# A change to a kernel

A Trainium2 kernel in raw Bass. Each change is traced through the code before it is run; then its result is given, and at the end why.

## The inputs

From the reference program:

~~~python
D_MODEL = 1024
BATCH = 1
SEQ = 256
DEPTH = 2
DEC_BATCH = 8
DEC_SEQ = 1
PAST_LEN = 2048
PAGE_SIZE = 128
GDN_HEADS = 4
GDN_DK = 128
GDN_DV = 128
GDN_CONV = 4
MLA_HEADS = 8
MLA_Q_LORA = 256
MLA_KV_LORA = 128
MLA_NOPE = 64
MLA_ROPE = 32
MLA_VDIM = 64
ROPE_BASE = 10000.0
ATTN_BLOCK = 128
ML_HEADS = 4
ML_DK = 64
ML_DV = 128
CHUNK = 64
D_FF = 2816
FFN_CONV = 3
NORM_EPS = 1e-6
GDN_QK = GDN_HEADS * GDN_DK
GDN_V = GDN_HEADS * GDN_DV
GDN_QKV = 2 * GDN_QK + GDN_V
MLA_QHEAD = MLA_NOPE + MLA_ROPE
MLA_V = MLA_HEADS * MLA_VDIM
MLA_SCALE = MLA_QHEAD ** -0.5
ML_QK = ML_HEADS * ML_DK
ML_V = ML_HEADS * ML_DV
ML_QKV = 2 * ML_QK + ML_V
IN_SIZES = (GDN_QKV, GDN_HEADS, GDN_HEADS, GDN_V, MLA_Q_LORA, MLA_KV_LORA, MLA_ROPE, ML_QKV, ML_HEADS, ML_HEADS, ML_V, 3 * D_MODEL)
IN_WIDTH = sum(IN_SIZES)
kernel_name = 'hybrid_gdn_mla_mlstm_convffn_step'
~~~

The reference program's inputs, by name, type and shape:

~~~text
x_prompt: float32 [1, 256, 1024]
x_sample: float32 [8, 1, 1024]
cache_kv_latent: float32 [2, 160, 128, 128]
cache_k_rope: float32 [2, 160, 128, 32]
state_gdn_conv: float32 [2, 8, 3, 1536]
state_gdn_S: float32 [2, 8, 4, 128, 128]
state_mlstm_C: float32 [2, 8, 4, 64, 128]
state_mlstm_n: float32 [2, 8, 4, 64]
state_mlstm_m: float32 [2, 8, 4]
state_ffn_conv: float32 [2, 8, 2, 2816]
page_table: int32 [8, 16]
norm1_g: float32 [2, 1024]
w_in: float32 [2, 1024, 7088]
gdn_conv_w: float32 [2, 4, 1536]
gdn_A_log: float32 [2, 4]
gdn_dt_bias: float32 [2, 4]
gdn_norm_g: float32 [2, 128]
mla_q_norm_g: float32 [2, 256]
mla_w_uq: float32 [2, 256, 768]
mla_kv_norm_g: float32 [2, 128]
mla_w_uk: float32 [2, 128, 512]
mla_w_uv: float32 [2, 128, 512]
ml_b_i: float32 [2, 4]
ml_b_f: float32 [2, 4]
ml_norm_g: float32 [2, 128]
w_branch_a: float32 [2, 512, 1024]
w_branch_b: float32 [2, 512, 1024]
w_branch_c: float32 [2, 512, 1024]
w_out: float32 [2, 1024, 1024]
norm2_g: float32 [2, 1024]
ffn_w_up: float32 [2, 1024, 5632]
ffn_conv_w: float32 [2, 3, 2816]
ffn_conv_b: float32 [2, 2816]
ffn_w_down: float32 [2, 2816, 1024]
final_norm_g: float32 [1024]
~~~

## The kernel

This version passes the check below. Parts that the changes do not touch are left out, as marked.

~~~python
from contextlib import ExitStack
import numpy as np
import concourse.bass as bass
from concourse import mybir
F32 = mybir.dt.float32
I32 = mybir.dt.int32
U32 = mybir.dt.uint32
ALU = mybir.AluOpType
ACT = mybir.ActivationFunctionType
AX_X = mybir.AxisListType.X
P = 128
D, KT = 1024, 8
L = 2
TP, NB = 256, 8
# ... lines 15 to 18 left out
FFC = 22
# ... lines 20 to 22 left out
NR = 16
# ... lines 24 to 28 left out
SLOTS = 8
N_IN = 33
UNITS = N_IN + 24 + 12 + 8 + 2 * FFC + FFC
C_ID, C_ONE, C_INC, C_LVL = 0, 128, 256, 384
# ... lines 33 to 44 left out
GATE, BRANCH = 2 * N_IN, 2 * N_IN + 6
# ... lines 46 to 59 left out
EARLY = early_products()
PIECES = [e for e in EARLY for _ in e[2]]
LAST_PIECE = [k + 1 == len(PIECES) or PIECES[k + 1] != e for k, e in enumerate(PIECES)]
STREAM = [2, 3, 4, 5, 0, 1, *range(6, 34)] + [h for e in EARLY for h in e[2]] + [h for n in range(8) for h in branch(n, 1)]
STREAM += list(range(GATE + 72, 2 * UNITS))
assert sorted(STREAM) == list(range(2 * UNITS))
ROWS_AT = STREAM.index(0) // 2
assert STREAM[2 * ROWS_AT:2 * ROWS_AT + 2] == [0, 1]
def schedule():
    s, piece = [], [0]
    def add(name, n=1, reader="A", first=0):
        s.extend((name, i, reader) for i in range(first, first + n))
    def half(n):
        for _ in range(n):
            name, i, _, reader = PIECES[piece[0]]
            if LAST_PIECE[piece[0]]:
                s.append((name, i, reader))
            piece[0] += 1
# ... lines 78 to 92 left out
        half(1)
    add("vn0"); half(1); add("s1"); add("o0"); add("ks", 1, "V"); half(1); add("vn1"); half(1); add("o1"); add("s2", 1, "V")
    add("bcM", 4, "V"); half(1); add("bcI", 4, "V"); half(1)
    add("mkT", 2); add("mvT", 2); add("sk", 1, "V"); add("mqk", 2, "V"); add("os", 1, "V"); half(2)
    add("mn0"); add("mc1"); half(2)
    add("out", 4, "V"); half(1); add("na"); add("out", 4, "V", 4); half(1)
    add("mn1"); add("mc2", 1, "V"); half(3)
    s.extend(("bcN", i, "V") for i in (2, 3, 4, 5, 1, 0)); half(2)
    add("mkvT"); add("mvvT", 1, "V"); half(2)
    add("mout", 4, "V"); half(1); add("mq"); add("md"); add("em", 1, "V"); add("mo"); half(3); add("nc", 1, "V"); half(1)
    add("uq", 8, "V"); add("bcK", 4, "V")
    add("uk", 4); add("uv", 2); add("ql")
# ... lines 105 to 135 stand in the diff
        mixed = name == "l2" or mixed and name != "wb"
        for e in ([first_page[name, i]] if (name, i) in first_page else []) + [(name, i)]:
            if e in bank_of:
                continue
            if e[0] == "lsum":
                held.discard(bank_of["ss", e[1]])
            first, n = (0, 8) if not mixed else (6, 2) if name in early else (0, 6)
            turn[n] = (turn[n] + 1) % n
            while first + turn[n] in held:
                turn[n] = (turn[n] + 1) % n
            b = first + turn[n]
            bank_of[e], before[e], user[b] = b, user.get(b), e
            if e[0] == "ss":
                held.add(b)
    return bank_of, before, user
BANK_OF, BEFORE, LAST_USER = turn_banks()
# ... lines 152 to 158 stand in the diff
    page_max=2, powers_turned=2, page_scored=6, ctx_added=2, page_sums=2, par_loaded=16, prow_loaded=64, packed=1, probs=2, probs_raw=2, qk_squares=1, q_nope=8, query_zeros=1,
    l2_root=1, na_root=1, query_blocks=1, row_e=1, row_ea=1,
    row_ln=1, row_m=1, row_m0=1, row_u=1, rows_act=1, rows_dve=1, s_decayed=8, s_loaded=16,
    sample_pads=1, window_zero=1, sconv=1, sconv_tanh=1, silu=13, st_ckv=16, st_conv=16, st_ffn=16,
    st_kr=16, st_m=16, st_pc=32, st_ps=16, st_sc=128, st_sn=32, st_sa=64, st_sb=64, scores_packed=2, solve_clear=1, v_diag=1, z_tanh=4,
)
class Region:
    def __init__(self, arena, at, end):
        self.arena, self.at, self.end = arena, at, end
    def take(self, n, p=P):
        a = self.at
# ... lines 170 to 175 left out
def build(nc, a):
    with ExitStack() as ctx:
        arena = ctx.enter_context(nc.sbuf_tensor("arena", [P, ARENA], F32))
# ... lines 179 to 184 left out
        ring = fix.take(SLOTS * 1024)
# ... lines 186 to 210 left out
        ident = const[:, C_ID:C_ID + 128]
# ... lines 212 to 239 left out
        to_rows = ident.rearrange("p (h n) -> p h n", h=4)
# ... lines 241 to 297 left out
        ss = r.take3(8, 384)
        lat = [arena[:, ml_at + 2048 * n:ml_at + 2048 * (n + 1)] for n in range(2)] + [r.take(2048) for _ in range(2)]
        paged_at = r.at
        r = Region(arena, s_at + 4096, ARENA)
        ltt = r.take(4096).rearrange("p (t i n) -> p t i n", t=2, i=4)
        ql_at = r.at
        r.take(288)
        ql_pad = arena[:, ql_at:ql_at + 256].rearrange("p (g s m) -> p g s m", g=2, s=4)
# ... lines 306 to 308 left out
        lat += [r.take(2048) for _ in range(4)]
# ... lines 310 to 314 left out
        ppt, cx = (arena[:, rot_at + 512 * i:rot_at + 512 * (i + 1)] for i in range(2))
# ... lines 316 to 327 left out
        w_landed = [sem(f"w_landed{i}") for i in range(SLOTS)]
        runs, landed, total = [], [], [0] * SLOTS
        for u in range(L * UNITS):
            i, j = STREAM[2 * (u % UNITS)], STREAM[2 * (u % UNITS) + 1]
            runs.append([(i, 0, 2)] if u and i % 2 == 0 and j == i + 1 else [(i, 0, 1), (j, 1, 1)])
            total[u % SLOTS] += 16 * len(runs[-1]) if u else 16
            landed.append(total[u % SLOTS])
        w_started, first_half = sem("w_started"), sem("first_half")
        out_ready = sem("out_ready")
        read_by = {"A": sem("read_by_scalar"), "V": sem("read_by_vector")}
# ... lines 338 to 351 left out
        NOUT = len(SCHED)
        def at(l, name, k):
            return signal[name], l * SIGNALS[name] + k
        def up(name, n=1):
            given[name] += n
            return signal[name], n
        def out(l, name, i=0):
            return out_ready, l * NOUT + WHERE[name, i] + 1
        def evac(l, name, i=0):
            reader, k = RANK[name, i]
            return read_by[reader], l * len(READS[reader]) + k + 1
        reads = {"A": 0, "V": 0}
        def read(name, i=0):
            reader, k = RANK[name, i]
            assert reads[reader] == k, (name, i, READS[reader][reads[reader]])
            reads[reader] += 1
            return read_by[reader], 1
        def bank(name, i=0):
            return banks[:, BANK_OF[name, i], :]
        roots, totals = cols[:, 0:3], bank("fd", 0)[:, 0:3]
        last_rms = [bank("fd", i)[:, 0:TT] for i in (1, 2)]
        def slot(j):
            k = 8 * (j % 4) + 4 * (j // 4)
            return slice(k, k + 4)
        def heads(ap, n):
            return ap.rearrange("p (h n) -> p h n", n=n)
        OWN = dict(act=400, dve=500, pool=120)
        def stepper(eng, which, l):
            count = [0]
            def link(ins):
                count[0] += 1
                ins.then_inc(own[which], 1)
                eng.wait_ge(own[which], l * OWN[which] + count[0])
            def close():
                assert count[0] < OWN[which]
                eng.sem_inc(own[which], OWN[which] - count[0])
            return link, close
        block = ctx.enter_context(nc.Block())
        @block.sync
        def _(sp):
# ... lines 392 to 397 stand in the diff
                if u == 1:
                    for i in range(2, 4):
# ... lines 400 to 405 stand in the diff
                        load_x(1)
                        continue
                    sp.dma_start(ring[:, slot + 512 * at_:slot + 512 * (at_ + n)],
                                 units[u // UNITS * UNITS + h // 2][:, 512 * (h % 2):512 * (h % 2 + n)]).then_inc(w_landed[u % SLOTS], 16)
            for k, n in ((0, 2), (2, 2), (4, 1)):
                sp.wait_ge(last_norm, k + n)
                sp.dma_start(a["y"][:, TT * k:TT * (k + n)], hn[:, k:k + n, :].rearrange("p k n -> p (k n)")).then_inc(y_out, 16)
            sp.wait_ge(y_out, 80)
        @block.tensor
        def _(pe):
            for l in range(L):
# ... lines 417 to 429 left out
                def in_order(name, i=0):
                    assert SCHED[order[0]][:2] == (name, i), (SCHED[order[0]], name, i)
                    order[0] += 1
                def claim(name, i=0, *operands):
                    in_order(name, i)
                    return open_bank(name, i, *operands)
                def weights(dst, rhs, k, start=True, stop=True, needs=()):
                    for j in range(k):
                        if j < len(needs) and needs[j]:
                            pe.wait_ge(*needs[j])
                        unit, part = divmod(l * UNITS * 8 + tile[0], 8)
                        slot = unit % SLOTS
# ... lines 442 to 453 left out
                def key_weights(b, rhs, start, stop):
                    for j in range(4):
                        unit, part = divmod(l * UNITS * 8 + tile[0], 8)
                        slot = unit % SLOTS
# ... lines 458 to 473 left out
                piece, early = [0], [None]
                def half(n):
                    for _ in range(n):
                        k = piece[0]
                        name, i, parts, _ = PIECES[k]
                        first = k == 0 or LAST_PIECE[k - 1]
                        if (name, i) == ("wa", 0):
                            pe.wait_ge(*evac(l, "bcN", 5))
                        if (name, i) == ("wc", 0):
                            pe.wait_ge(*evac(l, "bcK", 3))
                        if first:
                            early[0] = open_bank(name, i)
                        rhs = oa if name == "wa" else oc if name == "wc" else hn if first else hn[:, 4:8, :]
                        if (name, i) == ("pa", 1):
                            mm = key_weights(early[0], rhs, first, LAST_PIECE[k])
                        else:
                            mm = weights(early[0][:, 0:TT], rhs, 4, first, LAST_PIECE[k])
                        if LAST_PIECE[k]:
                            in_order(name, i)
                            mm.then_inc(out_ready, 1)
                        piece[0] += 1
                def total(name, k):
                    pe.wait_ge(*at(l, "norm_sum", k))
                    b = claim(name)
                    nc.tensor.matmul(b[:, 0:TT], ones, nsum, start=True, stop=True).then_inc(out_ready, 1)
                project("pq", 0, raw, needs=each("norm_raw", 0))
# ... lines 500 to 511 left out
                project("pq", 2, hn, needs=each("hidden_norm", 0))
# ... lines 513 to 524 left out
                for c_ in range(NCH):
                    for q, row in enumerate((R_G, R_B, R_KD, R_BEG, R_W, R_WK)):
                        mm = nc.tensor.transpose(b[:, (c_ * 6 + q) * 4:(c_ * 6 + q) * 4 + 4],
                                                 rows[0:4, row, c_ * P:(c_ + 1) * P], ident[0:4, 0:4])
                mm.then_inc(out_ready, 1)
                def spread(name, h, row, first=0, last=TT):
                    b = claim(name, h)
                    s = 32 * h
                    nc.tensor.matmul(b[:, 0:last - first], ident[s:s + 4, s + h:s + h + 1].to_broadcast((4, P)),
# ... lines 534 to 540 left out
                for i in range(8):
                    h, r_ = (i + 4) % 4, i < 4
                    mm = nc.tensor.matmul(b[32 * h:32 * h + 32, 0:TT], pick[:, 7 - r_:39 - r_], l2sq[:, h + 4 * r_, :],
# ... lines 544 to 546 left out
                def lengths(i):
                    b = claim("bcL", i)
                    s, r_ = 32 * (i % 4), i // 4
                    nc.tensor.matmul(b[:, 0:TT], ident[s:s + 2, s + r_:s + r_ + 1].to_broadcast((2, P)), l2row[s:s + 2],
# ... lines 551 to 560 left out
                for c_ in range(NCH):
                    b = claim("kT", c_, ("bcL", 7))
                    for h in range(NH):
                        mm = nc.tensor.transpose(b[:, h * P:(h + 1) * P], qkv[:, 4 + h, c_ * P:(c_ + 1) * P], ident)
                    mm.then_inc(out_ready, 1)
                for i in range(8):
                    c_, h = divmod(i, NH)
                    b = claim("aq", i, ("bcB", h), ("bcL", h))
                    nc.tensor.matmul(heads(b[:, 0:256], P), qkv[:, 4 + h, c_ * P:(c_ + 1) * P],
# ... lines 570 to 579 left out
                for c_ in range(NCH):
                    b = claim("vT", c_)
                    for h in range(NH):
                        mm = nc.tensor.transpose(b[:, h * P:(h + 1) * P], qkv[:, 8 + h, c_ * P:(c_ + 1) * P], ident)
# ... lines 584 to 620 left out
                nc.tensor.transpose(b[:, 0:P], kpad.rearrange("p h n -> p (h n)"), ident).then_inc(out_ready, 1)
                b = claim("vvT")
                plain()
                nc.tensor.transpose(b[:, 0:P], vpad.rearrange("p h n -> p (h n)"), ident)
# ... lines 625 to 667 left out
                for c_ in range(NCH):
                    b = claim("mkT", c_, ("pm", 3))
                    for t in range(2):
                        mm = nc.tensor.transpose(b[:, t * P:(t + 1) * P], mk[:, t, c_ * P:(c_ + 1) * P], ident)
                    mm.then_inc(out_ready, 1)
                for c_ in range(NCH):
                    b = claim("mvT", c_, ("pm", 7))
                    for h in range(NH):
                        mm = nc.tensor.transpose(b[:, h * P:(h + 1) * P], mv[:, h, c_ * P:(c_ + 1) * P], ident)
# ... lines 677 to 693 left out
                nc.tensor.matmul(heads(b[:, 0:NS], NB), vnew, vsel, start=True, stop=True).then_inc(out_ready, 1)
# ... lines 695 to 741 left out
                for i in (2, 3, 4, 5, 1, 0):
                    b = claim("bcN", i)
                    s, r_ = (32 * (i - 2), 0) if i >= 2 else (32 * (1 - i), 1)
                    nc.tensor.matmul(b[:, 0:TT], ident[s:s + 2, s + r_:s + r_ + 1].to_broadcast((2, P)), nrow[s:s + 2],
# ... lines 746 to 750 left out
                nc.tensor.transpose(b[0:64, 0:P], kwpad.rearrange("p t n -> p (t n)"), ident)
                nc.tensor.matmul(b[64:128, 0:P], kwpad.rearrange("p t n -> p (t n)"), ident, start=True, stop=True,
# ... lines 753 to 755 left out
                nc.tensor.transpose(b[0:64, 0:P], mvpad.rearrange("p t n -> p (t n)"), ident)
                nc.tensor.matmul(b[64:128, 0:P], mvpad.rearrange("p t n -> p (t n)"), ident, start=True, stop=True,
# ... lines 758 to 787 left out
                nc.tensor.matmul(heads(b[:, 0:NS], NB), mrows, to_rows[:, :, 0:NB], start=True, stop=True).then_inc(out_ready, 1)
# ... lines 789 to 802 left out
                for i in range(4):
                    b = claim("bcK", i)
                    s = 32 * i
                    nc.tensor.matmul(b[:, 0:TT], ident[s:s + 4, s + i:s + i + 1].to_broadcast((4, P)), crow[s:s + 4],
# ... lines 807 to 821 left out
                pe.wait_ge(*at(l, "key_copied", 2))
# ... lines 823 to 832 left out
                def values(g):
                    pe.wait_ge(*at(l, "probs", g + 1))
                    for k in range(3 * g, 3 * g + 3):
                        b = claim("ptT", k)
                        for i in range(4 * k, 4 * k + 4):
                            h, t = divmod(i, 3)
                            mm = nc.tensor.transpose(b[:, (i % 4) * P:(i % 4 + 1) * P], ss[:, h, t * P:(t + 1) * P], ident)
# ... lines 840 to 864 left out
                b = claim("ckB")
                for g in range(2):
                    mm = nc.tensor.matmul(b[0:32, g * P:(g + 1) * P],
                                          ckrep[:, 32 * g:32 * g + 32], ident,
                                          start=True, stop=True)
                mm.then_inc(out_ready, 1)
                def turned_lat(n):
                    return ltt[:, n % 2].rearrange("p i (q t) -> p (i q) t", t=P)
                def pages(n):
                    g, s_ = divmod(n, 4)
                    pe.wait_ge(*at(l, f"lat_in{n}", 32))
                    if s_ == 0:
# ... lines 877 to 894 stand in the diff
                        in_order("ss", g)
                        mm.then_inc(out_ready, 1)
                    else:
                        mm.then_inc(*up("page_scored"))
                def top(g):
                    pe.wait_ge(*at(l, "page_max", g + 1))
                    b = claim("mxT", g)
                    plain()
                    nc.tensor.transpose(b[0:1, 0:P], rmax[:, g:g + 1], ident).then_inc(out_ready, 1)
                    half(1)
                    b = claim("mxB", g, ("mxT", g))
                    nc.tensor.matmul(b[:, 0:1], mrow4, ones[0:1, 0:1],
                                     start=True, stop=True).then_inc(out_ready, 1)
                def turned(g):
# ... lines 909 to 912 left out
                    b = claim("lsum", g)
                    nc.tensor.matmul(b[:, 0:1], same, psum[:, g:g + 1], start=True, stop=True).then_inc(out_ready, 1)
                def context(g):
                    pe.wait_ge(*at(l, "powers_turned", g + 1))
                    b = claim("cx", g)
                    for s_ in range(4):
                        for q in range(4):
                            for i in range(4):
                                r_ = 4 * q + i
                                mm = nc.tensor.matmul(b[32 * i:32 * i + 32, s_ * P:(s_ + 1) * P],
                                                      ppt[:, q * P + 32 * i:q * P + 32 * i + 32],
                                                      lat[4 * g + s_][:, r_ * P:(r_ + 1) * P],
                                                      start=(q == 0), stop=(q == 3), skip_group_check=True)
                    mm.then_inc(out_ready, 1)
                def combine(g):
                    pe.wait_ge(*at(l, "ctx_added", g + 1))
                    b = claim("cmb", g)
                    for s_ in range(4):
                        mm = nc.tensor.matmul(b[:, s_ * 8:(s_ + 1) * 8], cx[:, s_ * P:(s_ + 1) * P], same[:, 8 * s_:8 * s_ + 8],
                                              start=True, stop=True)
                    mm.then_inc(out_ready, 1)
                for n in range(4):
# ... lines 935 to 949 stand in the diff
                turned(1)
                context(1)
                half(3)
                combine(1)
                half(len(PIECES) - piece[0])
                b = claim("ov", 0, ("cmb", 1))
                for h in range(MH):
                    t, s_ = divmod(h, 2)
                    mm = nc.tensor.matmul(b[64 * s_:64 * s_ + 64, t * NB:(t + 1) * NB], wuv[:, h * 64:(h + 1) * 64], ctxs[:, h, :],
                                          start=True, stop=True, skip_group_check=True)
                mm.then_inc(out_ready, 1)
# ... lines 961 to 964 left out
                project("fg", 0, raw, needs=each("norm_raw", 8))
                total("n2", 14)
                project("fu", 0, raw)
                for j in range(1, FFC):
                    project("fg", j, hn, needs=each("hidden_norm", 8) if j == 1 else ())
                    project("fu", j, hn)
                for n in range(8):
                    project("fd", n, hid, FFC, needs=[] if n else [at(l, "hidden", 1)] + [None] * (SB - 1) + [at(l, "hidden", 2)])
                assert order[0] == NOUT and tile[0] == UNITS * 8 and piece[0] == len(PIECES)
# ... lines 974 to 982 left out
            for b in last_rms:
                for i, s in enumerate(tokens[:2]):
                    nc.tensor.matmul(b[:, s], roots[:, i:i + 1].to_broadcast((P, P)), ident, start=True, stop=True, skip_group_check=True)
                nc.tensor.matmul(b[:, TP:TT], roots[96:128, 2:3].to_broadcast((32, P)), ident[96:128, P - NB:P],
                                 start=True, stop=True, skip_group_check=True).then_inc(last_spread, 1)
        @block.scalar
        def _(act):
# ... lines 990 to 1000 left out
            for k in range(KT):
                if k % 2 == 0:
                    act.wait_ge(x_in[k // 2], 16)
                A(qkv[:, k, :], x[:, k, :], ACT.Square).then_inc(*up("norm_square"))
            act.wait_ge(const_in, 16)
            preload()
            for l in range(L):
# ... lines 1008 to 1011 left out
                piece = [0]
                def half(n):
                    for _ in range(n):
                        name, i, _, reader = PIECES[piece[0]]
                        piece[0] += 1
                        if not LAST_PIECE[piece[0] - 1] or reader == "V":
                            continue
                        b = bank(name, i)
                        act.wait_ge(*out(l, name, i))
                        if name == "pm" and i < 2:
                            copy(mq[0:64, 2 * i, :], b[0:64, 0:TT])
                            last = copy(mq[64:128, 2 * i + 1, :], b[64:128, 0:TT])
                        elif name == "pm" and i < 4:
                            last = copy(mk[:, i - 2, :], b[:, 0:TT], 0.125)
                        elif name == "pm" and i < 8:
                            last = copy(mv[:, i - 4, :], b[:, 0:TT])
                        elif name == "pm":
                            last = A(mo[:, i - 8, :], b[:, 0:TT], ACT.Tanh, scale=0.5)
                        elif name == "pa" and i == 0:
                            last = copy(ckv, b[:, 0:TT])
                        elif name == "pa":
                            last = copy(cq[:, i - 2, :], b[:, 0:TT])
                        elif name == "ga":
                            last = A(mg[:, i, :], b[:, 0:TT], ACT.Tanh, scale=0.5)
                        else:
                            if name == "gb":
                                act.wait_ge(*at(l, "branch_c", i + 1))
                            last = A(gx[:, i, :], b[:, 0:TT], ACT.Tanh, scale=0.5)
                        last.then_inc(*read(name, i))
# ... lines 1041 to 1114 left out
                for c_ in range(NCH):
                    even, odd = slice(64 * c_, 64 * c_ + 32), slice(64 * c_ + 32, 64 * c_ + 64)
                    act.wait_ge(*out(l, "Y", 10 + c_))
                    copy(ym[odd, :, 0:32], heads(bank("Y", 10 + c_)[odd, 0:256], 32)).then_inc(*read("Y", 10 + c_))
# ... lines 1119 to 1125 left out
                for c_ in range(NCH):
                    act.wait_ge(*out(l, "Y", 12 + c_))
                    copy(ym[64:128, 4 * c_:4 * c_ + 4, :], heads(bank("Y", 12 + c_)[64:128, 0:256], 64)).then_inc(*read("Y", 12 + c_))
# ... lines 1129 to 1134 left out
                copy(vn, heads(bank("vn0"), P)).then_inc(*read("vn0"))
                half(1)
                act.wait_ge(*out(l, "s1"))
                copy(s1, heads(bank("s1"), P)).then_inc(*read("s1"))
                act.wait_ge(*out(l, "o0"))
                copy(oa[:, :, 0:P], heads(bank("o0"), P)).then_inc(*read("o0"))
                half(1)
                act.wait_ge(*out(l, "vn1"))
                copy(vn, heads(bank("vn1"), P), -1.0).then_inc(*read("vn1"))
                half(1)
                act.wait_ge(*out(l, "o1"))
                copy(oa[:, :, P:TP], heads(bank("o1"), P)).then_inc(*read("o1"))
# ... lines 1147 to 1154 left out
                for c_ in range(NCH):
                    act.wait_ge(*out(l, "mvT", c_))
                    copy(vt[:, 4 * c_:4 * c_ + 4, 0:P], heads(bank("mvT", c_), P)).then_inc(*read("mvT", c_))
# ... lines 1158 to 1161 left out
                copy(oc[:, :, 0:P], heads(bank("mn0"), P)).then_inc(*read("mn0"))
# ... lines 1163 to 1177 left out
                copy(oc[:, :, P:TP], heads(bank("mn1"), P)).then_inc(*read("mn1"))
# ... lines 1179 to 1189 left out
                copy(oc[:, :, TP:TT], heads(bank("mo")[:, 0:NS], NB)).then_inc(*read("mo"))
# ... lines 1191 to 1210 left out
                for g in range(2):
                    last = copy(arena[:, ql_at + P * g:ql_at + P * g + 160].rearrange("p (s m) -> p s m", s=4)[:, :, 0:8],
                                heads(bank("ql")[:, 0:64], 8)[:, :, 4 * g:4 * g + 4].rearrange("p h s -> p s h"))
                last.then_inc(*read("ql"))
                def powers_of(g):
                    act.wait_ge(*at(l, "neg_max", g + 1))
                    for h in range(4 * g, 4 * g + 4):
                        for t, s in enumerate((slice(0, P), slice(P, 3 * P))):
                            last = A(ss[:, h, s], ss[:, h, s], ACT.Exp, scale=SCALE, bias=nmx[:, t, h:h + 1], accum_out=smm[:, t, h:h + 1])
                    last.then_inc(*up("probs_raw"))
                def values(g):
                    for k in range(3 * g, 3 * g + 3):
                        act.wait_ge(*out(l, "ptT", k))
                        copy(ptt[:, 4 * k:4 * k + 4, :], heads(bank("ptT", k), P)).then_inc(*read("ptT", k))
# ... lines 1225 to 1238 left out
                def scored(n):
                    if n % 4 == 3:
                        return out(l, "ss", n // 4)
# ... lines 1242 to 1245 left out
                def pages(n):
                    for i in (0, 2):
                        act.wait_ge(*out(l, "ltr", 4 * n + i))
                        if n >= 2 and i == 0:
                            act.wait_ge(*scored(n - 2))
                        copy(ltt[:, n % 2, i, :], bank("ltr", 4 * n + i)).then_inc(*read("ltr", 4 * n + i))
                    half(1)
                def powers(g):
                    act.wait_ge(*out(l, "ss", g))
                    act.wait_ge(*evac(l, "mxB", g))
                    if g:
                        act.wait_ge(*at(l, "powers_turned", g))
                    A(pnew[:, g:g + 1], snew[:, g:g + 1], ACT.Exp, scale=SCALE, bias=negm[0:32, g:g + 1])
                    A(pp, bank("ss", g), ACT.Exp, scale=SCALE, bias=negm[:, g:g + 1], accum_out=psum[:, g:g + 1]).then_inc(*read("ss", g))
                def context(g):
                    act.wait_ge(*out(l, "cx", g))
                    act.wait_ge(*evac(l, "lsum", g))
                    if g:
                        act.wait_ge(*out(l, "cmb", g - 1))
                    copy(cx, bank("cx", g), rsum[:, g:g + 1]).then_inc(*read("cx", g))
                for n in range(4):
# ... lines 1267 to 1279 stand in the diff
                context(1)
                half(len(PIECES) - piece[0])
                act.wait_ge(*out(l, "ov"))
                copy(ob[:, :, TP:TT], heads(bank("ov")[:, 0:NS], NB)).then_inc(*read("ov"))
                preload()
                act.wait_ge(*out(l, "n2"))
                A(rms, bank("n2")[:, 0:TT], ACT.Sqrt, scale=1.0 / D, bias=EPS).then_inc(*read("n2"))
                act.wait_ge(*at(l, "st_ckv", 16))
                for j in range(FFC):
                    if j:
                        act.wait_ge(*out(l, "fg", j))
# ... lines 1291 to 1304 left out
                if l + 1 < L:
                    act.wait_ge(*at(l, "hidden", 2))
# ... lines 1307 to 1317 left out
        def _(dve):
            V = nc.vector
            stt, tt_, ts = V.scalar_tensor_tensor, V.tensor_tensor, V.tensor_scalar
            def norm_part(k, square_of, sum_of, first=0):
# ... lines 1322 to 1326 left out
                else:
                    ts(raw[:, k, :], x[:, k, :], par[:, (Q_N2 if first else Q_N1) + k:(Q_N2 if first else Q_N1) + k + 1], None,
                       ALU.mult).then_inc(*up("norm_raw"))
# ... lines 1330 to 1334 left out
            def norm_tile(m, k, first):
                norm_part(k, lambda c: up("norm_square") if c is None else at(m, "norm_square", first + c),
                          lambda c: up("norm_sum") if c is None else at(m, "norm_sum", first // 8 * 7 + c), first)
# ... lines 1338 to 1361 left out
            def add_square(k):
                dve.wait_ge(*at(0, "norm_square", k + 1))
                if k > 1:
                    dve.wait_ge(*at(0, "norm_sum", k - 1))
                tt_(nsum, qkv[:, k, :], qkv[:, 0, :] if k == 1 else nsum, ALU.add).then_inc(*up("norm_sum"))
            for k in range(KT):
                if k % 2 == 0:
                    dve.wait_ge(x_in[k // 2], 16)
                ts(raw[:, k, :], x[:, k, :], par[:, Q_N1 + k:Q_N1 + k + 1], None, ALU.mult).then_inc(*up("norm_raw"))
# ... lines 1371 to 1378 left out
            for i in range(4):
                s = slice(32 * i, 32 * i + 32)
                V.tensor_copy(same[s].rearrange("p (i m) -> p i m", i=4), ident[s, s].unsqueeze(1).to_broadcast((32, 4, 32)))
                last = V.tensor_copy(same_wide[s, P:], ident[s, 32 * i:32 * i + 24])
# ... lines 1383 to 1385 left out
            for l in range(L):
                reads["V"] = 0
                link, close = stepper(dve, "dve", l)
                def normalise(name):
                    dve.wait_ge(*evac(l, name))
                    link(V.reciprocal(rms, rms))
                    for k in range(KT):
                        tt_(hn[:, k, :], raw[:, k, :], rms, ALU.mult).then_inc(*up("hidden_norm"))
                dve.wait_ge(layer_open, l + 1)
                V.memset(ci[:, :, 24:27], 0.0)
                unit_ = l * UNITS + ROWS_AT
                slot_ = unit_ % SLOTS
# ... lines 1398 to 1482 left out
                dve.wait_ge(*at(l, "hist_loaded", 16))
# ... lines 1484 to 1527 left out
                for i in range(8):
                    dve.wait_ge(*out(l, "aq", i))
                    tt_(aq[:, i], heads(bank("aq", i)[:, 0:256], P), dec[:, i:i + 1, :].to_broadcast((P, 2, P)), ALU.mult).then_inc(*read("aq", i))
# ... lines 1531 to 1549 left out
                piece = [0]
                def half(n):
                    for _ in range(n):
                        name, i, _, reader = PIECES[piece[0]]
                        piece[0] += 1
                        if LAST_PIECE[piece[0] - 1] and reader == "V":
                            if name == "pa":
                                early_pa(i)
                            elif name == "wa":
                                early_wa(i)
                            else:
                                early_wc(i)
# ... lines 1562 to 1615 left out
                ts(tm[32:64, :, 0:32], heads(bank("T", 10)[32:64, 0:256], 32), -1.0, None, ALU.mult).then_inc(*read("T", 10))
# ... lines 1617 to 1621 left out
                for c_ in range(NCH):
                    even, odd = slice(64 * c_, 64 * c_ + 32), slice(64 * c_ + 32, 64 * c_ + 64)
                    dve.wait_ge(*out(l, "TT", 10 + c_))
                    ts(tt[even, :, odd], heads(bank("TT", 10 + c_)[even, 0:256], 32), -1.0, None, ALU.mult).then_inc(*read("TT", 10 + c_))
                half(2)
                for c_ in range(NCH):
                    dve.wait_ge(*out(l, "TT", 12 + c_))
                    ts(tt[0:64, 4 * c_:4 * c_ + 4, 64:128], heads(bank("TT", 12 + c_)[0:64, 0:256], 64), -1.0, None, ALU.mult).then_inc(*read("TT", 12 + c_))
# ... lines 1630 to 1676 left out
                for c_ in range(NCH):
                    dve.wait_ge(*out(l, "mqk", c_))
                    tt_(pt[:, 4 * c_:4 * c_ + 4, :], dm[:, 4 * c_:4 * c_ + 4, :], heads(bank("mqk", c_), P), ALU.mult).then_inc(*read("mqk", c_))
# ... lines 1680 to 1682 left out
                V.tensor_copy(oa[:, :, TP:TT], heads(bank("os")[:, 0:NS], NB)).then_inc(*read("os"))
# ... lines 1684 to 1687 left out
                def add_outer(j):
                    dve.wait_ge(*out(l, "out", j))
                    s = slot(j)
                    tt_(S[:, s, :], S[:, s, :], heads(bank("out", j), P), ALU.subtract).then_inc(*read("out", j))
# ... lines 1692 to 1726 left out
                for j in range(4):
# ... lines 1728 to 1730 left out
                    tt_(C[:, s, :], C[:, s, :], heads(bank("mout", j), P), ALU.add).then_inc(*read("mout", j))
# ... lines 1732 to 1769 left out
                def masked(g):
                    for h in range(4 * g, 4 * g + 4):
                        dve.wait_ge(*out(l, "sc", h))
                        tt_(ss[:, h, :], bank("sc", h)[:, 0:384], caus, ALU.add).then_inc(*read("sc", h))
                    dve.wait_ge(*evac(l, "sc", 4 * g + 3))
                    s = slice(4 * g, 4 * g + 4)
                    V.tensor_reduce(mx[:, 0, s], ss[:, s, 0:P], AX_X, ALU.max)
                    link(V.tensor_reduce(mx[:, 1, s], ss[:, s, P:3 * P], AX_X, ALU.max))
                    ts(nmx[:, :, s], mx[:, :, s], -SCALE, None, ALU.mult).then_inc(*up("neg_max"))
                def divided(g):
# ... lines 1780 to 1782 left out
                    tt_(ss[:, s, 0:P], ss[:, s, 0:P], smm[:, 0, s].unsqueeze(2).to_broadcast((P, 4, P)), ALU.mult)
                    tt_(ss[:, s, P:3 * P], ss[:, s, P:3 * P], smm[:, 1, s].unsqueeze(2).to_broadcast((P, 4, 2 * P)), ALU.mult).then_inc(*up("probs"))
# ... lines 1785 to 1804 left out
                V.tensor_copy(snew, bank("sn")[0:32, 0:2]).then_inc(*read("sn"))
                dve.wait_ge(*out(l, "ckB"))
                V.tensor_copy(ckb, heads(bank("ckB")[0:32, 0:2 * P], P)).then_inc(*read("ckB"))
                dve.wait_ge(*at(l, "st_pc", 32))
                dve.wait_ge(*at(l, "st_sn", 32))
                dve.wait_ge(*at(l, "st_conv", 16))
                def scored(n):
                    if n % 4 == 3:
                        return out(l, "ss", n // 4)
                    return at(l, "page_scored", 3 * (n // 4) + n % 4 + 1)
                def pages(n):
                    dve.wait_ge(*at(l, f"lat_in{n}", 32))
# ... lines 1817 to 1825 stand in the diff
                    link(V.tensor_reduce(rmax[:, g:g + 1], bank("ss", g), AX_X, ALU.max))
                    dve.wait_ge(*evac(l, "sn"))
                    tt_(rmax[0:32, g:g + 1], rmax[0:32, g:g + 1], snew[:, g:g + 1], ALU.max).then_inc(*up("page_max"))
                    half(n)
                    dve.wait_ge(*out(l, "mxT", g))
                    link(V.tensor_reduce(mrow, bank("mxT", g)[0:1, 0:P].rearrange("p (i m) -> p m i", i=4), AX_X, ALU.max))
                    V.tensor_copy(mrow4.rearrange("p (i m) -> p i m", i=4), mrow.unsqueeze(1).to_broadcast((1, 4, 32))).then_inc(*read("mxT", g))
                    half(1)
                    dve.wait_ge(*out(l, "mxB", g))
                    ts(negm[:, g:g + 1], bank("mxB", g)[:, 0:1], -SCALE, None, ALU.mult).then_inc(*read("mxB", g))
                    dve.wait_ge(*evac(l, "ss", g))
                    if g:
                        dve.wait_ge(*out(l, "cx", g - 1))
                    V.transpose(ppt, pp).then_inc(*up("powers_turned"))
                    tt_(psum[0:32, g:g + 1], psum[0:32, g:g + 1], pnew[:, g:g + 1], ALU.add).then_inc(*up("page_sums"))
                def total(g):
                    dve.wait_ge(*out(l, "lsum", g))
                    V.reciprocal(rsum[:, g:g + 1], bank("lsum", g)[:, 0:1]).then_inc(*read("lsum", g))
                    dve.wait_ge(*evac(l, "lsum", g))
                    link(tt_(pnr[:, g:g + 1], pnew[:, g:g + 1], rsum[0:32, g:g + 1], ALU.mult))
                def newest(g):
                    dve.wait_ge(*evac(l, "ckB"))
                    dve.wait_ge(*evac(l, "cx", g))
                    c4 = cx[0:32].rearrange("p (s n) -> p s n", s=4)
                    stt(c4, ckb[:, g:g + 1, :].to_broadcast((32, 4, P)), pnr[:, g:g + 1], c4, ALU.mult, ALU.add).then_inc(*up("ctx_added"))
                def combined(g):
                    dve.wait_ge(*out(l, "cmb", g))
                    V.tensor_copy(ctxs[:, :, 4 * g:4 * g + 4], bank("cmb", g)[:, 0:32].rearrange("p (s h) -> p h s", s=4)).then_inc(*read("cmb", g))
# ... lines 1854 to 1868 stand in the diff
                newest(1)
                half(3)
                combined(1)
                half(len(PIECES) - piece[0])
                dve.wait_ge(*out(l, "ov"))
                for n in range(8):
                    dve.wait_ge(*out(l, "wb", n))
                    dve.wait_ge(*evac(l, "gb", n))
                    stt(gx[:, n, :], gx[:, n, :], 1.0, bank("wb", n)[:, 0:TT], ALU.add, ALU.mult).then_inc(*read("wb", n))
                    dve.wait_ge(*evac(l, "wb", n))
                    dve.wait_ge(*at(l, "branch_c", n + 1))
                    tt_(mg[:, n, :], mg[:, n, :], gx[:, n, :], ALU.add).then_inc(*up("merged"))
# ... lines 1881 to 1906 left out
                for j in range(FFC):
# ... lines 1908 to 1931 left out
                    elif j == SB:
                        sample_gate(parts[0], 1)
                        dve.wait_ge(*evac(l, "fu", SB))
                        tt_(hid[:, parts[0], TP:TT], fcs[:, parts[0]], us[:, parts[0]], ALU.mult).then_inc(*up("hidden"))
                dve.wait_ge(*evac(l, "fu", FFC - 1))
                tt_(hid[:, parts[1], TP:TT], fcs[:, parts[1]], us[:, parts[1]], ALU.mult).then_inc(*up("hidden"))
                for n in range(NB):
                    dve.wait_ge(*at(l, f"lat_in{n}", 32))
# ... lines 1940 to 1957 left out
        def _(pool):
# ... lines 1959 to 1961 left out
            dma(idx_raw[:], a["pages"]).then_inc(idx_ready, 16)
# ... lines 1963 to 1974 left out
            def history(l):
                dma(ci[:, :, 0:24], a["conv0"][l].rearrange("p (j n) -> p j n", j=12)).then_inc(*up("hist_loaded", 16))
# ... lines 1977 to 1985 left out
            for l in range(L):
                link, close = stepper(pool, "pool", l)
                pool.wait_ge(*evac(l, "pq", 11))
                pool.wait_ge(*at(l, "hist_loaded", 16))
# ... lines 1990 to 2073 left out
                for s in (64, 96):
                    nc.gpsimd.tensor_copy(kf[s:s + 32, :, 0:TP], kr[64:96, 0:TP].unsqueeze(1).to_broadcast((32, MH, TP))).then_inc(*up("key_copied"))
                    pool.wait_ge(*at(l, "key_copied", 1 + (s == 96)))
                def gather(n):
                    rows_ = bass.IndirectOffsetOnAxis(page_row[:, n:n + 1], 0)
                    nc.gpsimd.indirect_dma_start(lat[n], None, a["lat"], rows_).then_inc(*up(f"lat_in{n}", 16))
                    nc.gpsimd.indirect_dma_start(key[n], None, a["key"], rows_).then_inc(*up(f"lat_in{n}", 16))
# ... lines 2081 to 2094 left out
                for n in range(5, NB):
                    pool.wait_ge(*out(l, "ltr", 4 * (n - 4) + 3))
# ... lines 2097 to 2111 left out
                pool.wait_ge(*at(l, "hidden", 2))
# ... lines 2113 to 2141 left out
    before = [small, qkv, zz]
# ... lines 2143 to 2149 left out
    up = tiles(w_up)
# ... lines 2151 to 2175 left out
def kernel(**inputs):
# ... lines 2177 to 2209 left out
    arrays["lat"] = w["cache_kv_latent"].reshape(L * NPOOL * 8, NR * 128)
    arrays["key"] = w["cache_k_rope"].reshape(L * NPOOL * 8, NR * 32)
    arrays["pages"] = np.repeat(np.ascontiguousarray(w["page_table"].T), 8, axis=0).astype(np.int32)
# ... lines 2213 to 2251 left out
~~~

## The check

Each version is built for the chip and then run in the instruction-level simulator with its race detector on. The run must end, and the outputs must be finite and agree with the reference within bounds. A version can fail by a data race, a semaphore race, a deadlock, NaN or inf, wrong values, a read of memory that it has not written, or a refusal by the build. The simulator fills memory that was never written with NaN and refuses most reads of bytes that still belong to an earlier tile.

## Change 1, to the kernel above

~~~diff
--- before.py
+++ after.py
@@ -105,31 +105,28 @@
     add("sc", 4, "V"); half(2); add("sc", 4, "V", 4); half(8)
     add("ptT", 3); half(1); add("pv", 2); half(1); add("ptT", 3, "A", 3); half(1); add("pv", 2, "A", 2)
     add("sn", 1, "V"); add("ckB", 1, "V")
-    def pages(n):
+    for n in range(4):
         s.extend(("ltr", 4 * n + i, "AV"[i % 2]) for i in range(4))
         half(1)
-    for n in range(4):
-        pages(n)
-    add("ss"); half(1); add("mxT", 1, "V"); half(1); add("mxB", 1, "V")
-    pages(4); half(1); add("lsum", 1, "V")
-    pages(5); add("cx")
-    pages(6); half(1); add("cmb", 1, "V")
-    pages(7)
-    add("ss", 1, "A", 1); half(2); add("mxT", 1, "V", 1); half(1); add("mxB", 1, "V", 1); half(4); add("lsum", 1, "V", 1); add("cx", 1, "A", 1); half(3); add("cmb", 1, "V", 1); half(len(PIECES) - piece[0])
+    add("ss"); half(1); add("mxT", 1, "V"); half(1); add("mxB", 1, "V"); half(3); add("lsum", 1, "V"); add("cx")
+    at_context = N_IN + piece[0] // 2
+    half(2); add("cmb", 1, "V"); half(11)
+    half(4); add("ss", 1, "A", 1)
+    half(2); add("mxT", 1, "V", 1); half(1); add("mxB", 1, "V", 1); half(4); add("lsum", 1, "V", 1); add("cx", 1, "A", 1); half(3); add("cmb", 1, "V", 1); half(len(PIECES) - piece[0])
     add("ov")
     add("wb", 8, "V"); add("pw", 8, "V")
     add("fg", 1, "V"); add("n2"); add("fu", 1, "V")
     for j in range(1, FFC):
         s += [("fg", j, "A"), ("fu", j, "V")]
     add("fd", 8, "V")
-    return s
-SCHED = schedule()
+    return s, at_context + SLOTS - 1
+SCHED, BLOCKS_AT = schedule()
 WHERE = {(n, i): k for k, (n, i, _) in enumerate(SCHED)}
 READ_AT = {(n, i): WHERE["mxB", i] if n == "ss" else k for (n, i), k in WHERE.items()}
 READS = {r: sorted((e[:2] for e in SCHED if e[2] == r), key=READ_AT.get) for r in "AV"}
 RANK = {e: (r, k) for r in READS for k, e in enumerate(READS[r])}
 def turn_banks():
-    first_page = {("ltr", 0): ("ss", 0), ("ltr", 16): ("ss", 1)}
+    first_page = {("ltr", 0): ("ss", 0), ("cmb", 0): ("ss", 1)}
     early = {e[0] for e in EARLY}
     bank_of, before, user, turn, held, mixed = {}, {}, {}, {8: -1, 6: -1, 2: -1}, set(), False
     for name, i, _ in SCHED:
@@ -152,7 +149,7 @@
 SIGNALS = dict(
     branch_c=8, c_decayed=1, c_loaded=32, conv=12, conv_state=1, conv_tanh=12, decay_exp=1,
     decay_masked=1, diag_set=3, ffn_conv=22, ffn_sconv=2, ffn_stanh=2, ffn_tail=22, ffn_tanh=22, ffn_zeros=1, fh_loaded=16,
-    hidden=2, hidden_norm=16, norm_raw=16, norm_square=16, norm_sum=14, hist_loaded=16, key_copied=2, key_turned=8, **{f"lat_in{n}": 32 for n in range(8)},
+    hidden=2, hidden_norm=16, norm_raw=16, norm_square=16, norm_sum=14, hist_loaded=16, key_copied=2, key_turned=8, lat_turned=16, **{f"lat_blocks{n}": 64 for n in range(4, 8)}, **{f"lat_in{n}": 32 for n in range(8)},
     inverse=1, inverse_turned=1, m_loaded=64, mdecay_exp=1, mdecay_in=4, mdecay_masked=1, merged=8, mla_q=16, mla_kv=16,
     msample_kv=1, mv_diag=1, n_loaded=32, neg_max=2, new_products=1, next_rows=1,
     oa_scaled=1, oa_squares=1, oc_raw=1, oc_root=1, oc_inverse=1, oc_squares=1, ones_column=1, pads_zero=2,
@@ -392,6 +389,13 @@
             units = a["weights"]
             def load_x(i):
                 sp.dma_start(x[:, 2 * i:2 * i + 2, :].rearrange("p k n -> p (k n)"), a["x"][:, 2 * TT * i:2 * TT * (i + 1)]).then_inc(x_in[i], 16)
+            def blocks_of_latents(l):
+                sp.wait_ge(*out(l, "cx", 0))
+                for n in range(4, NB):
+                    sp.wait_ge(*at(l, f"lat_in{n}", 32))
+                    for q in range(4):
+                        sp.dma_start(lat[n - 4][32 * q:32 * q + 32, :].rearrange("i (b r j) -> i b r j", b=4, r=NR),
+                                     lat[n].rearrange("(b i) (r q j) -> q i b r j", b=4, q=4, r=NR)[q]).then_inc(*up(f"lat_blocks{n}", 16))
             sp.dma_start(par, a["par"][0]).then_inc(*up("par_loaded", 16))
             for u in range(L * UNITS):
                 slot = (u % SLOTS) * 1024
@@ -400,6 +404,8 @@
                         load_x(i)
                 if u >= SLOTS:
                     sp.wait_ge(w_started, u - SLOTS + 2)
+                if u % UNITS == BLOCKS_AT:
+                    blocks_of_latents(u // UNITS)
                 for h, at_, n in runs[u]:
                     if u == 0 and at_ == 0:
                         sp.dma_start(ring[:, 0:512], units[h // 2][:, 512 * (h % 2):512 * (h % 2) + 512]).then_inc(first_half, 16)
@@ -877,18 +883,23 @@
                         sb = open_bank("ss", g)
                     else:
                         sb = bank("ss", g)
+                    if n < 4:
+                        for i in range(4):
+                            b = claim("ltr", 4 * n + i)
+                            for q in range(4):
+                                r_ = 4 * i + q
+                                mm = nc.tensor.transpose(b[:, q * P:(q + 1) * P], lat[n][:, r_ * P:(r_ + 1) * P], ident)
+                            mm.then_inc(out_ready, 1)
+                    half(1)
+                    if n < 4:
+                        pe.wait_ge(*evac(l, "ltr", 4 * n + 2))
+                        pe.wait_ge(*evac(l, "ltr", 4 * n + 3))
+                        pe.wait_ge(*at(l, "key_turned", n + 1))
+                    else:
+                        pe.wait_ge(*at(l, "lat_turned", 4 * (n - 3)))
                     for i in range(4):
-                        b = claim("ltr", 4 * n + i)
-                        for q in range(4):
-                            r_ = 4 * i + q
-                            mm = nc.tensor.transpose(b[:, q * P:(q + 1) * P], lat[n][:, r_ * P:(r_ + 1) * P], ident)
-                        mm.then_inc(out_ready, 1)
-                    half(1)
-                    pe.wait_ge(*evac(l, "ltr", 4 * n + 2))
-                    pe.wait_ge(*evac(l, "ltr", 4 * n + 3))
-                    pe.wait_ge(*at(l, "key_turned", n + 1))
-                    for i in range(4):
-                        nc.tensor.matmul(heads(sb[32 * i:32 * i + 32, :], 32), ql_pad[:, g, s_, :], turned_lat(n)[:, :, 32 * i:32 * i + 32],
+                        turned = heads(ltt[:, n % 2, i, :], 32) if n >= 4 else turned_lat(n)[:, :, 32 * i:32 * i + 32]
+                        nc.tensor.matmul(heads(sb[32 * i:32 * i + 32, :], 32), ql_pad[:, g, s_, :], turned,
                                          start=(s_ == 0), stop=False, skip_group_check=True)
                     mm = nc.tensor.matmul(sb, qr_pad[:, g, s_, :], krt[:, n % 2, :], start=False, stop=(s_ == 3), skip_group_check=True)
                     if s_ == 3:
@@ -935,15 +946,14 @@
                     pages(n)
                 half(1)
                 top(0)
-                pages(4)
-                half(1)
+                half(3)
                 turned(0)
-                pages(5)
                 context(0)
-                pages(6)
-                half(1)
+                half(2)
                 combine(0)
-                pages(7)
+                half(11)
+                for n in range(4, NB):
+                    pages(n)
                 half(2)
                 top(1)
                 half(3)
@@ -1267,13 +1277,10 @@
                     pages(n)
                 half(2)
                 powers(0)
-                pages(4)
-                half(1)
-                pages(5)
+                half(3)
                 context(0)
-                pages(6)
-                half(1)
-                pages(7)
+                half(13)
+                half(4)
                 half(3)
                 powers(1)
                 half(4)
@@ -1817,9 +1824,14 @@
                     if n >= 2:
                         dve.wait_ge(*scored(n - 2))
                     V.transpose(krt[:, n % 2, :], key[n]).then_inc(*up("key_turned"))
-                    for i in (1, 3):
-                        dve.wait_ge(*out(l, "ltr", 4 * n + i))
-                        V.tensor_copy(ltt[:, n % 2, i, :], bank("ltr", 4 * n + i)).then_inc(*read("ltr", 4 * n + i))
+                    if n < 4:
+                        for i in (1, 3):
+                            dve.wait_ge(*out(l, "ltr", 4 * n + i))
+                            V.tensor_copy(ltt[:, n % 2, i, :], bank("ltr", 4 * n + i)).then_inc(*read("ltr", 4 * n + i))
+                    else:
+                        dve.wait_ge(*at(l, f"lat_blocks{n}", 64))
+                        for i in range(4):
+                            V.transpose(ltt[:, n % 2, i, :], lat[n - 4][:, 512 * i:512 * i + 512]).then_inc(*up("lat_turned"))
                     half(1)
                 def top(g, n):
                     dve.wait_ge(*out(l, "ss", g))
@@ -1854,15 +1866,14 @@
                 for n in range(4):
                     pages(n)
                 top(0, 1)
-                pages(4)
-                half(1)
+                half(3)
                 total(0)
-                pages(5)
                 newest(0)
-                pages(6)
-                half(1)
+                half(2)
                 combined(0)
-                pages(7)
+                half(11)
+                for n in range(4, NB):
+                    pages(n)
                 top(1, 2)
                 half(4)
                 total(1)
~~~

### Trace

**1. Hunks in order.**
- `schedule()`: `ltr` 16..31 leave SCHED. Pages 4..7 become one `half(4)` call before `ss` 1. It also returns `at_context + SLOTS - 1` as `BLOCKS_AT`.
- `turn_banks`: `ss` 1 gets its bank just before `cmb` 0.
- SIGNALS: adds `lat_turned=16` and `lat_blocks4..7=64`.
- `sync`: `blocks_of_latents` issues four SBUF-to-SBUF DMAs per page, `lat[n]` to `lat[n - 4]`. It runs when `u % UNITS == BLOCKS_AT`, after the `w_started` wait.
- `tensor` pages: n >= 4 has no transposes, waits on `lat_turned`, and reads `ltt` in another layout.
- `tensor` and `vector` order: pages 4..7 move behind `combine(0)` (`combined(0)` on `vector`) and 11 halves; on `scalar` only their halves remain, as `half(4)`.
- `vector` pages: n >= 4 waits for `lat_blocks{n}` at 64, then does four `V.transpose` calls into `ltt`.

**2. Does the new layout give the same scores?** Destination partition 32q+i, free (b r j), holds `lat[n][32b+i, 128r+32q+j]`. The Trainium skill, on the Vector engine, says its transpose works on separate 32x32 blocks. `ltt[32q+j, b, 32r+i]` is then that same element. `heads(ltt[:, n % 2, i, :], 32)` yields (r, token) for token block i, exactly what `turned_lat(n)[:, :, 32*i:32*i+32]` gave. The values agree if the DMA reads what its pattern says.

**3. Is the DMA's source pattern legal?** `"(b i) (r q j) -> q i b r j"` indexed by `[q]` leaves dims i, b, r, j. Dim i steps one partition, and b, a later dim, steps 32 partitions. The Trainium skill's DMA page says such an SBUF pattern builds and runs but mis-addresses, since the partition comes from dim 0 only. That is a real fault on the chip. Whether the simulator follows it is not stated. It matters only if these DMAs are reached.

**4. Overwrites.** `lat[0..3]` are last read by `context(0)`; `sp.wait_ge(*out(l, "cx", 0))` covers that. The source is covered by `lat_in{n}` at 32. For `ltt`, n=4 rewrites half 0, read by page 2's scores; `dve.wait_ge(*scored(n - 2))` waits for `page_scored` 3. For n=5 it waits for `out ss 0`. Both are ordered.

**5. Removed waits in PE.** `key_turned` is no longer awaited for n >= 4. On DVE the `krt` transpose is issued before the four `lat_turned` ones. The skill's PSUM page calls the VectorE queue strict FIFO, and `lat_turned` 4(n-3) comes from instructions behind it. The dropped `evac` waits were for the `ltr` copies into `ltt`, which no longer exist for n >= 4; `lat_turned` now shows `ltt` filled. Counts: `lat_turned` 4x4=16, `lat_blocks` 4x16=64, `page_scored` 3+3=6, `key_turned` 8. All equal their SIGNALS.

**6. Order of halves.** After `cx` 0, SCHED has 2, `cmb`, 11, 4, `ss`, 2, `mxT`, 1, `mxB`.
- PE: 2, combine, 11, four pages of 1, 2, `top` with 1. Equal.
- ACT: 13+4+3 = 20 before `powers(1)`; SCHED 2+11+4+2+1 = 20. Equal.
- DVE: 2, combined, 11, pages, `top(1, 2)`. Equal.

`ss` 1 is allotted within banks 0..5, is held until `lsum` 1, and its earlier user precedes `cmb` 0. No fault here.

**7. When does SP reach `BLOCKS_AT`?** Let p be `piece[0]` at `context(0)`. Then at_context = `N_IN + piece[0] // 2` = 33 + p//2, and BLOCKS_AT = 33 + p//2 + 7 = 40 + p//2. Before the block DMAs, SP passes `sp.wait_ge(w_started, u - SLOTS + 2)`, which here is w_started >= 34 + p//2.

**8. Is 33 + p//2 the unit that PE is on?** `STREAM` opens with `[2, 3, 4, 5, 0, 1, *range(6, 34)]`: 6 + 28 = 34 halves, hence 17 units. The early pieces follow at once. Each half is four tiles, and a unit is eight (`divmod(l * UNITS * 8 + tile[0], 8)`). Piece k therefore sits in unit (34 + k)//2 = 17 + k//2. N_IN = 33 would be right only if all 66 input halves came ahead of the pieces; 32 of them are themselves early pieces (`pm`, `pa` among them). The formula is 16 units too high.

**9. How far can PE go without the blocks?** After `context(0)` PE does `half(2)`, `half(11)`, then `pages(4)` with one `half(1)`: 14 halves. Halves started: 34 + p + 14 = 48 + p, so 24 + p//2 units for even p, or 25 + p//2 for odd p. Then it stops at `pe.wait_ge(*at(l, "lat_turned", 4))`. That needs DVE's transposes, behind `dve.wait_ge(*at(l, "lat_blocks4", 64))`, which needs SP's DMAs, which need w_started at 34 + p//2. The shortfall is 9 or 10 units whatever p is.

**10. Numbers.** SCHED places 27 or more halves after the context. Total pieces are 138 - 34 less the `branch(n, 1)` halves; with one of these per n, that is 96. Take p = 68: BLOCKS_AT = 33 + 34 + 7 = 74, and SP needs w_started 68. PE has started 116 halves, 58 units. SP stops at u with u - 6 > 58, i.e. at u = 65. Even all 96 pieces would end at unit 65.

**11. Could `w_started` count differently?** Its increment is in left-out lines. But the wait guards the slot of unit u - 8, and u - 6 started units means u - 7 has begun and u - 8 has been read. Counting each half would let SP overwrite a slot still unread, so one per unit is the meaning that the printed wait supports.

**12. Can another path free it?** Loads up to u = 64 do not advance `w_started`; only PE does. ACT's halves wait on PE outputs. `blocks_of_latents` is called nowhere else. BLOCKS_AT lies below UNITS = 143, so it is meant to fire in layer 0, and the cycle closes there on every timing.

**13. Weighing.** The cycle PE to DVE to SP to PE is certain in layer 0, and it precedes the first block DMA. The partition-stepping source pattern of step 3 would come second and is never executed. The forecast is a deadlock, with PE at `lat_turned`, DVE at `lat_blocks4` and SP at `w_started`.

Verdict before the run: it deadlocks (chance of passing: 5 in 100).

### Result

The version was refused by the build.

~~~text
AssertionError: Cannot rearrange SBTensorHandle or PSumTensorHandle across different partitions
  line 2240, in kernel: build(nc, aps)
  line 387, in build: @block.sync
  line 408, in _: blocks_of_latents(u // UNITS)
  line 398, in blocks_of_latents: lat[n].rearrange("(b i) (r q j) -> q i b r j", b=4, q=4, r=NR)[q]).then_inc(*up(f"lat_blocks{n}", 16))
~~~

## Trying a fix

Step 3 found the pattern that line 398 now has refused: `(b i)` splits `lat[n]`'s partitions. Each block b needs its own DMA over 32 partitions, so 16 per page, counting 256. Steps 8 and 9 found a second fault, `BLOCKS_AT` 16 units late, mended too.

~~~diff
--- before.py
+++ after.py
@@ -110,5 +110,5 @@
         half(1)
     add("ss"); half(1); add("mxT", 1, "V"); half(1); add("mxB", 1, "V"); half(3); add("lsum", 1, "V"); add("cx")
-    at_context = N_IN + piece[0] // 2
+    at_context = (STREAM.index(PIECES[0][2][0]) + piece[0]) // 2
     half(2); add("cmb", 1, "V"); half(11)
     half(4); add("ss", 1, "A", 1)
@@ -150,5 +150,5 @@
     branch_c=8, c_decayed=1, c_loaded=32, conv=12, conv_state=1, conv_tanh=12, decay_exp=1,
     decay_masked=1, diag_set=3, ffn_conv=22, ffn_sconv=2, ffn_stanh=2, ffn_tail=22, ffn_tanh=22, ffn_zeros=1, fh_loaded=16,
-    hidden=2, hidden_norm=16, norm_raw=16, norm_square=16, norm_sum=14, hist_loaded=16, key_copied=2, key_turned=8, lat_turned=16, **{f"lat_blocks{n}": 64 for n in range(4, 8)}, **{f"lat_in{n}": 32 for n in range(8)},
+    hidden=2, hidden_norm=16, norm_raw=16, norm_square=16, norm_sum=14, hist_loaded=16, key_copied=2, key_turned=8, lat_turned=16, **{f"lat_blocks{n}": 256 for n in range(4, 8)}, **{f"lat_in{n}": 32 for n in range(8)},
     inverse=1, inverse_turned=1, m_loaded=64, mdecay_exp=1, mdecay_in=4, mdecay_masked=1, merged=8, mla_q=16, mla_kv=16,
     msample_kv=1, mv_diag=1, n_loaded=32, neg_max=2, new_products=1, next_rows=1,
@@ -395,6 +395,7 @@
                     sp.wait_ge(*at(l, f"lat_in{n}", 32))
                     for q in range(4):
-                        sp.dma_start(lat[n - 4][32 * q:32 * q + 32, :].rearrange("i (b r j) -> i b r j", b=4, r=NR),
-                                     lat[n].rearrange("(b i) (r q j) -> q i b r j", b=4, q=4, r=NR)[q]).then_inc(*up(f"lat_blocks{n}", 16))
+                        for i in range(4):
+                            sp.dma_start(lat[n - 4][32 * q:32 * q + 32, 512 * i:512 * i + 512].rearrange("p (r j) -> p r j", r=NR),
+                                         lat[n][32 * i:32 * i + 32, :].rearrange("p (r q j) -> p r q j", q=4, r=NR)[:, :, q, :]).then_inc(*up(f"lat_blocks{n}", 16))
             sp.dma_start(par, a["par"][0]).then_inc(*up("par_loaded", 16))
             for u in range(L * UNITS):
@@ -1830,5 +1831,5 @@
                             V.tensor_copy(ltt[:, n % 2, i, :], bank("ltr", 4 * n + i)).then_inc(*read("ltr", 4 * n + i))
                     else:
-                        dve.wait_ge(*at(l, f"lat_blocks{n}", 64))
+                        dve.wait_ge(*at(l, f"lat_blocks{n}", 256))
                         for i in range(4):
                             V.transpose(ltt[:, n % 2, i, :], lat[n - 4][:, 512 * i:512 * i + 512]).then_inc(*up("lat_turned"))
~~~

Each source now starts at one block of 32 partitions and only its free dimension is split, so the refusal should go; 16 DMAs of 16 make the 256 awaited. With 34 halves ahead of the pieces, `BLOCKS_AT` becomes 24 + p//2, and its `w_started` count is reached by the halves that follow `context(0)`. The risks are left-out users of `lat[0]` to `lat[3]`, whose lives now last longer, and a left-out wait on a removed `ltr`. Passing is somewhat likelier than not. Chance of passing: 66 in 100.

The patched version passed the check.

The run confirms that 16 DMAs per page, 256 counted, build and give right values; the patched version was not run on a chip. The patch cures the refusal and keeps the change, at four times the DMAs per page. The `BLOCKS_AT` edit was not tested alone, and rests on a left-out `w_started` increment. The forecast's "is reached by the halves that follow `context(0)`" holds for even p; for odd p it is already reached.

## Why change 1 failed

The rule is the builder's, stated in the message: an `SBTensorHandle` or `PSumTensorHandle`, here the one behind `lat[n]`, may not be rearranged across different partitions. It guards what step 3 says of a chip, that the partition comes from dim 0 only. The view is an argument of `sp.dma_start`, so it is made while `@block.sync` is traced, before any semaphore counts. Before the change, the printed reads of `lat` sliced free columns and kept the partition dim whole.

On a chip. The build refuses this version, so no program exists and nothing reaches a chip.

The trace in hindsight. Step 3 went wrong. It saw that `b` "steps 32 partitions", then took "builds and runs" as settling what this builder does, and held that the fault "matters only if these DMAs are reached". Step 13 repeats that: the pattern "would come second and is never executed". The printed code shows otherwise: the Python test `u % UNITS == BLOCKS_AT` is met at build time whatever `w_started` would reach.

The arithmetic of steps 7 to 9 holds, given one `w_started` increment per unit as step 11 argues: 34 + p//2 units needed, against 24 or 25 + p//2 started. No run showed the deadlock. In the patched version the demand at `BLOCKS_AT` is 18 + p//2.

In step 10, p = 68 and 96 pieces rest on an assumed single half per `branch(n, 1)`, which no printed line gives; the shortfall does not need either number.

To carry over. When a change adds a rearranged view of an SBUF range, check that the rearrangement neither splits the partition dim nor moves it, and count a violation as a build-time candidate. Taking a slice of partitions before the rearrangement is allowed, as the patch does with `lat[n][32 * i:32 * i + 32, :]`. It is met before any deadlock in the program that the same code would generate.
